# A change to a kernel

A Trainium2 kernel in Tile for eight cores. Each change is traced through the code before it is run; then its result is given, and at the end why.

## The inputs

From the reference program:

~~~python
D_MODEL = 1024
BATCH = 1
SEQ = 1024
DEPTH = 1
SSM_EXPAND = 2
SSM_D_INNER = SSM_EXPAND * D_MODEL
SSM_HEAD_DIM = 64
SSM_HEADS = SSM_D_INNER // SSM_HEAD_DIM
SSM_GROUPS = 4
SSM_HEADS_PER_GROUP = SSM_HEADS // SSM_GROUPS
SSM_D_STATE = 128
SSM_CONV = 4
SSM_CHUNK = 128
SSM_BC_DIM = SSM_GROUPS * SSM_D_STATE
SSM_CONV_DIM = SSM_D_INNER + 2 * SSM_BC_DIM
SSM_NORM_GROUP = SSM_D_INNER // SSM_GROUPS
SSM_DT_MIN = 0.001
SSM_DT_MAX = 0.1
LRU_WIDTH = 1280
LRU_BLOCKS = 10
LRU_BLOCK = LRU_WIDTH // LRU_BLOCKS
LRU_CONV = 4
LRU_C = 8.0
FFN_HIDDEN = -(-8 * D_MODEL // (3 * 256)) * 256
RMS_EPS = 1e-6
N_GATES = 2 * D_MODEL
IN_PROJ_DIM = N_GATES + SSM_D_INNER + SSM_CONV_DIM + SSM_HEADS + 2 * LRU_WIDTH
IN_SPLITS = (
    N_GATES,
    N_GATES + SSM_D_INNER,
    N_GATES + SSM_D_INNER + SSM_CONV_DIM,
    N_GATES + SSM_D_INNER + SSM_CONV_DIM + SSM_HEADS,
    N_GATES + SSM_D_INNER + SSM_CONV_DIM + SSM_HEADS + LRU_WIDTH,
)
~~~

The reference program's inputs, by name, type and shape, before any split over the cores:

~~~text
x: bfloat16 [1, 1024, 1024]
norm1_w: bfloat16 [1, 1024]
w_in: bfloat16 [1, 1024, 9760]
b_branch_gate: bfloat16 [1, 2048]
ssm_conv_w: bfloat16 [1, 4, 3072]
ssm_conv_b: bfloat16 [1, 3072]
ssm_dt_bias: bfloat16 [1, 32]
ssm_a_log: bfloat16 [1, 32]
ssm_d: bfloat16 [1, 32]
ssm_norm_w: bfloat16 [1, 2048]
w_out_ssm: bfloat16 [1, 2048, 1024]
lru_conv_w: bfloat16 [1, 4, 1280]
lru_conv_b: bfloat16 [1, 1280]
lru_w_r: bfloat16 [1, 10, 128, 128]
lru_b_r: bfloat16 [1, 1280]
lru_w_i: bfloat16 [1, 10, 128, 128]
lru_b_i: bfloat16 [1, 1280]
lru_lambda: bfloat16 [1, 1280]
w_out_lru: bfloat16 [1, 1280, 1024]
w_out: bfloat16 [1, 1024, 1024]
norm2_w: bfloat16 [1, 1024]
w_ffn_in: bfloat16 [1, 1024, 5632]
w_ffn_out: bfloat16 [1, 2816, 1024]
norm_f_w: bfloat16 [1024]
~~~

## The kernel

This version passes the check below.

~~~python
from concourse import mybir
import concourse.bass as bass
from concourse.kernels.custom_comms.mesh import (
    tile_mesh_allgather_device,
    tile_mesh_alltoall_device,
)
from concourse.libnrt import PhysicalAddress, logical_to_physical_core_id
from concourse.replica_groups import get_dma_mask_from_physical
AF = mybir.ActivationFunctionType
ALU = mybir.AluOpType
ET = mybir.EngineType
BF = mybir.dt.bfloat16
F32 = mybir.dt.float32
EPS = 1e-6
GROUPS = [list(range(8))]
KB = 1024
def input_shard_spec():
    return {"x": (None, ("core_a", "core_b", "hbm"), None)}
def kernel(tc, ins, outs):
    nc = tc.nc
    pid = nc.partition_id()
    with tc.sbuf_pool(name="cst", bufs=1) as cst_p, tc.sbuf_pool(name="mem", bufs=1) as mem, \
            tc.psum_pool(name="psb", bufs=3) as psb_p, tc.psum_pool(name="pss", bufs=2) as pss_p:
        with tc.manual_schedule(engines={ET.PE, ET.Activation, ET.DVE, ET.SP, ET.Pool}):
            body(tc, nc, pid, ins, outs, cst_p, mem, psb_p, pss_p)
def body(tc, nc, pid, ins, outs, cst_p, mem, psb_p, pss_p):
    grp = pid // 2
    quad = pid // 4
    out = outs[0]
    V, S, G, T, SY = nc.vector, nc.scalar, nc.gpsimd, nc.tensor, nc.sync
    def big(name):
        return psb_p.tile([128, 1024], F32, name=name, tag="big")
    def sm(shape, dt, name):
        return pss_p.tile(shape, dt, name=name, tag="sm")
    def at(off_kb, shape, dt, name):
        return mem.tile(shape, dt, name=name, offset=int(off_kb * KB))
    def cst(shape, dt, name):
        return cst_p.tile(shape, dt, name=name)
    xown = cst([128, 1024], BF, "xown")
    SY.dma_start(out=xown[:], in_=ins["x"][0])
    srow = cst([32, 128], BF, "srow")
    SY.dma_start(out=srow[24:32, :], in_=ins["norm1_w"][0].rearrange("(r c) -> r c", c=128))
    wv = ins["w_in"][0].rearrange("(k p) n -> p k n", p=128)
    wdt = cst([128, 8, 4], BF, "wdt")
    def load_w(w, off, n):
        SY.dma_start(out=w[:], in_=wv[:, :, bass.ds(off, n)])
    lx_o = [pid * 128, quad * 128 + 1024]
    wB = at(92, [128, 8, 128], BF, "wB")
    wC = at(94, [128, 8, 128], BF, "wC")
    wX = at(96, [128, 8, 256], BF, "wX")
    wZ = at(100, [128, 8, 256], BF, "wZ")
    wLX = [at(104 + 2 * b, [128, 8, 128], BF, "wLX%d" % b) for b in range(2)]
    wLY = [at(108 + 2 * b, [128, 8, 128], BF, "wLY%d" % b) for b in range(2)]
    wG = [at(112 + 2 * b, [128, 8, 128], BF, "wG%d" % b) for b in range(2)]
    SY.dma_start(out=srow[0:16, :], in_=ins["ssm_norm_w"][0].rearrange("(r c) -> r c", c=128))
    SY.dma_start(out=srow[16:24, :], in_=ins["norm2_w"][0].rearrange("(r c) -> r c", c=128))
    load_w(wB, grp * 128 + 6144, 128)
    SY.dma_start(out=wdt[:], in_=wv[:, :, bass.ds(pid * 4 + 7168, 4)])
    load_w(wC, grp * 128 + 6656, 128)
    S.preload_act_table_set("natural_log_exp_and_others")
    ones_f = cst([128, 128], F32, "ones_f")
    V.memset(ones_f[:], 1.0)
    ident_f = cst([128, 128], F32, "ident_f")
    G.affine_select(out=ident_f[:], in_=ones_f[:], pattern=[[-1, 128]], compare_op=ALU.is_equal,
                    fill=0.0, base=0, channel_multiplier=1)
    tri_f = cst([128, 128], F32, "tri_f")
    G.affine_select(out=tri_f[:], in_=ones_f[:], pattern=[[1, 128]], compare_op=ALU.is_ge,
                    fill=0.0, base=0, channel_multiplier=-1)
    prow = cst([128, 128], BF, "prow")
    V.memset(prow[:], 0.0)
    eps_c = cst([128, 1], F32, "eps_c")
    V.memset(eps_c[:], EPS)
    nhalf = cst([128, 4], F32, "nhalf")
    V.memset(nhalf[:], -0.5)
    ident = cst([128, 128], BF, "ident")
    V.tensor_copy(ident[:], ident_f[:])
    cw, cb = ins["ssm_conv_w"][0], ins["ssm_conv_b"]
    lw = ins["lru_conv_w"][0]
    for q in range(2):
        S.dma_start(out=prow[4 * q:4 * q + 4, :], in_=cw[:, bass.ds(pid * 256 + 128 * q, 128)])
    for q in range(2):
        S.dma_start(out=prow[8 + 4 * q:12 + 4 * q, :], in_=cw[:, bass.ds(grp * 128 + 2048 + 512 * q, 128)])
    hs = at(116, [128, 8, 128], BF, "hs")
    jk = at(118, [128, 1024], BF, "jk")
    ss = cst([128, 2], F32, "ss")
    rs = cst([128, 1], F32, "rs")
    S.activation(jk[:, 0:512], xown[:, 0:512], AF.Square, accum_out=ss[:, 0:1])
    V.scalar_tensor_tensor(jk[:, 512:1024], xown[:, 512:1024], 1.0, xown[:, 512:1024], op0=ALU.mult, op1=ALU.mult,
                           accum_out=ss[:, 1:2])
    V.tensor_tensor(rs[:], ss[:, 0:1], ss[:, 1:2], op=ALU.add)
    S.activation(rs[:], rs[:], AF.Ln, scale=1.0 / 1024, bias=eps_c[:])
    S.activation(rs[:], rs[:], AF.Exp, scale=-0.5)
    pt2 = sm([128, 32], BF, "pt2")
    T.transpose(pt2[:], srow[:], ident[0:32, 0:32])
    scol = cst([128, 32], F32, "scol")
    V.tensor_copy(scol[:, 24:32], pt2[:, 24:32])
    xn = at(120, [128, 1024], BF, "xn")
    for hf in range(2):
        V.tensor_scalar(xn[:, 512 * hf:512 * hf + 512], xown[:, 512 * hf:512 * hf + 512], rs[:], None, op0=ALU.mult)
    hT = [at(76 + 4 * i, [128, 8, 2, 128], BF, "hT%d" % i) for i in range(4)]
    for i in range(2):
        pT = sm([128, 4, 128], BF, "pT")
        for kk in range(4):
            k = 4 * i + kk
            T.transpose(pT[:, kk, :], xn[:, 128 * k:128 * k + 128], ident[:])
        V.tensor_tensor(hs[:, 4 * i:4 * i + 4, :], pT[:], scol[:, 24 + 4 * i:28 + 4 * i].unsqueeze(2).to_broadcast([128, 4, 128]),
                        op=ALU.mult)
    with tc.collective(replica_groups=GROUPS, shared_outs=[h_[:] for h_ in hT], sems=4) as cc:
        for i in range(4):
            cc.remote_dma_broadcast_einops(hT[i][:].rearrange("p r k t -> p r (k t)"),
                                           hs[:, 2 * i:2 * i + 2, :].rearrange("p k t -> p (k t)"),
                                           remote_sem=cc.sems[i], repeat="R p f -> S p R f")
        for i in range(4):
            cc.wait_inc(cc.sems[i], 16, acquire=[hT[i][:]])
    dtb = cst([128, 4], BF, "dtb")
    alog = cst([128, 4], BF, "alog")
    G.dma_start(out=dtb[:], in_=ins["ssm_dt_bias"][0, bass.ds(pid * 4, 4)].partition_broadcast(128))
    G.dma_start(out=alog[:], in_=ins["ssm_a_log"][0, bass.ds(pid * 4, 4)].partition_broadcast(128))
    S.dma_start(out=prow[16:18, :], in_=cb[0, bass.ds(pid * 256, 256)].rearrange("(q c) -> q c", c=128))
    S.dma_start(out=prow[18:20, :], in_=cb[0].rearrange("(g c) -> g c", c=512)[4:6, bass.ds(grp * 128, 128)])
    for i, nm in enumerate(("lru_conv_b", "lru_b_r", "lru_b_i", "lru_lambda")):
        G.dma_start(out=prow[32 + 10 * i:42 + 10 * i, :], in_=ins[nm][0].rearrange("(r c) -> r c", c=128))
    G.dma_start(out=prow[72:112, :], in_=lw.rearrange("k (r c) -> (k r) c", c=128))
    G.dma_start(out=prow[20:22, :], in_=ins["b_branch_gate"][0].rearrange("(b c) -> b c", b=2)[:, bass.ds(pid * 128, 128)])
    dsk = cst([128, 2], BF, "dsk")
    for q in range(2):
        for hh in range(2):
            G.dma_start(out=dsk[64 * hh:64 * hh + 64, q:q + 1],
                        in_=ins["ssm_d"][0, bass.ds(pid * 4 + 2 * q + hh, 1)].partition_broadcast(64))
    nf_b = cst([128, 1024], BF, "nf_b")
    V.tensor_copy(wX[:, 0, 0:1], hT[1][:, 0, 0, 0:1])
    load_w(wX, pid * 256 + 4096, 256)
    load_w(wZ, pid * 256 + 2048, 256)
    for b in range(2):
        load_w(wLX[b], lx_o[b] + 7200, 128)
    wr = cst([128, 4, 128], BF, "wr")
    for b in range(2):
        row = pid if b == 0 else quad + 8
        for m, nm in enumerate(("lru_w_r", "lru_w_i")):
            SY.dma_start(out=wr[:, 2 * b + m, :], in_=ins[nm][0, bass.ds(row, 1)].rearrange("h i j -> i (h j)"))
    for b in range(2):
        load_w(wLY[b], lx_o[b] + 8480, 128)
    for b in range(2):
        load_w(wG[b], pid * 128 + 1024 * b, 128)
    hl = cst([128, 128], BF, "hl")
    V.memset(hl[:], 0.0)
    ub = [at(182 + 2.0625 * i, [128, 1028], BF, "ub%d" % i) for i in range(2)]
    for u in ub:
        V.memset(u[:, 0:4], 0.0)
    i2 = cst([128, 32], BF, "i2")
    V.memset(i2[:], 0.0)
    V.tensor_tensor(i2[0:64, :], ident_f[0:64, 0:32], ident_f[0:64, 32:64], op=ALU.add)
    ni2 = cst([128, 32], BF, "ni2")
    V.tensor_scalar(ni2[:], i2[:], -1.0, None, op0=ALU.mult)
    ones = cst([128, 128], BF, "ones")
    V.tensor_copy(ones[:], ones_f[:])
    negmask = cst([128, 128], BF, "negmask")
    V.tensor_scalar(negmask[:], tri_f[:], 1.0, 1e30, op0=ALU.subtract, op1=ALU.mult)
    def proj_k(ps, w, j, ks, hfs=(0, 1)):
        for hf in hfs:
            o = ps[:, 512 * hf:512 * hf + 512].rearrange("p (r t) -> p r t", r=4)
            for k in ks:
                T.matmul(o, w[:, k, 128 * j:128 * j + 128], hT[k // 2][:, 4 * hf:4 * hf + 4, k % 2, :], start=(k == 0), stop=(k == 7))
    def proj(w, j, name):
        ps = big(name)
        proj_k(ps, w, j, range(8))
        return ps
    pB = big("pB")
    pC = big("pC")
    for i in range(4):
        proj_k(pB, wB, 0, (2 * i, 2 * i + 1))
        if i < 3:
            proj_k(pC, wC, 0, (2 * i, 2 * i + 1))
    pdt = sm([128, 8, 4], F32, "pdt")
    for c in range(8):
        for k in range(8):
            T.matmul(pdt[:, c, :], hT[k // 2][:, c, k % 2, :], wdt[:, k, :], start=(k == 0), stop=(k == 7))
    aexp = cst([128, 4], F32, "aexp")
    S.activation(aexp[:], alog[:], AF.Exp)
    proj_k(pC, wC, 0, (6, 7))
    pX0 = big("pX0")
    proj_k(pX0, wX, 0, range(8), (0,))
    pt = sm([128, 128], BF, "pt")
    T.transpose(pt[:], prow[:], ident[:])
    pcol = cst([128, 128], F32, "pcol")
    lcol = cst([128, 2, 8], F32, "lcol")
    dt = cst([128, 8, 4], F32, "dt")
    x1 = cst([128, 8, 4], F32, "x1")
    e1 = cst([128, 8, 4], F32, "e1")
    V.tensor_tensor(x1[:], pdt[:], dtb[:].unsqueeze(1).to_broadcast([128, 8, 4]), op=ALU.add)
    V.tensor_scalar(e1[:], x1[:], -1.0, None, op0=ALU.mult)
    V.tensor_tensor(e1[:], e1[:], x1[:], op=ALU.min)
    S.activation(e1[:], e1[:], AF.Exp)
    S.activation(e1[:], e1[:], AF.Ln, bias=1.0)
    V.tensor_copy(pcol[:], pt[:])
    ws = at(24, [128, 16, 1024], BF, "ws")
    wl = at(56, [128, 10, 1024], BF, "wl")
    wsv = ins["w_out_ssm"][0].rearrange("(k p) n -> p k n", p=128)
    V.tensor_copy(ws[:, 0, 0:1], pcol[:, 0:1])
    for i in range(2):
        SY.dma_start(out=ws[:, 8 * i:8 * i + 8], in_=wsv[:, 8 * i:8 * i + 8])
    SY.dma_start(out=wl[:], in_=ins["w_out_lru"][0].rearrange("(k p) n -> p k n", p=128))
    SY.dma_start(out=nf_b[:], in_=ins["norm_f_w"][:].partition_broadcast(128))
    pl_ = pcol[:, 32:112].rearrange("p (i b) -> p i b", b=10)
    for b in range(2):
        V.tensor_copy(lcol[:, b, :].unsqueeze(2), pl_[:, :, bass.ds(pid if b == 0 else quad + 8, 1)])
    nl = cst([128, 2], F32, "nl")
    V.tensor_scalar(nl[:], lcol[:, :, 3], -1.0, None, op0=ALU.mult)
    nab = cst([128, 2], F32, "nab")
    V.tensor_tensor(nab[:], nl[:], lcol[:, :, 3], op=ALU.min)
    V.scalar_tensor_tensor(dt[:], x1[:], 0.0, e1[:], op0=ALU.max, op1=ALU.add)
    S.activation(nab[:], nab[:], AF.Exp)
    S.activation(nab[:], nab[:], AF.Ln, bias=1.0)
    dA = cst([128, 8, 4], F32, "dA")
    V.scalar_tensor_tensor(dA[:], dt[:], -1.0, aexp[:].unsqueeze(1).to_broadcast([128, 8, 4]), op0=ALU.mult, op1=ALU.mult)
    pcs = sm([128, 2, 32], F32, "pcs")
    dA2 = dA[:].rearrange("p c h -> p (c h)")
    proj_k(pX0, wX, 0, range(8), (1,))
    T.matmul(pcs[:, 0, :], tri_f[:], dA2, start=True, stop=True)
    T.matmul(pcs[:, 1, :], ones_f[:], dA2, start=True, stop=True)
    csb = cst([128, 2, 32], F32, "csb")
    V.tensor_copy(csb[:], pcs[:])
    V.tensor_copy(hl[:, 0:32], csb[:, 0, :])
    V.tensor_tensor(hl[:, 32:64], csb[:, 0, :], hl[:, 0:32], op=ALU.subtract)
    dec = cst([128, 32], F32, "dec")
    V.tensor_tensor(dec[:], csb[:, 1, :], csb[:, 0, :], op=ALU.subtract)
    S.activation(dec[:], dec[:], AF.Exp)
    cd = cst([128, 8, 4], F32, "cd")
    S.activation(cd[:].rearrange("p c h -> p (c h)"), csb[:, 1, :], AF.Exp)
    S.preload_act_table_set("silu_and_others")
    def late_params():
        V.tensor_copy(scol[:, 0:24], pt3[:, 0:24])
        V.scalar_tensor_tensor(ch[:], nl[:], 0.0, nab[:], op0=ALU.max, op1=ALU.add)
        V.tensor_scalar(ch[:], ch[:], 4.0, None, op0=ALU.mult)
        V.tensor_scalar(nch[:], ch[:], -1.0, None, op0=ALU.mult)
        V.tensor_scalar(hb[:], lcol[:, :, 1:3], 0.5, None, op0=ALU.mult)
        V.tensor_scalar(hg[:], pcol[:, 20:22], 0.5, None, op0=ALU.mult)
        V.tensor_copy(dsk_f[:], dsk[:])
    dtd = cst([128, 8, 4], F32, "dtd")
    ch = cst([128, 2], F32, "ch")
    nch = cst([128, 2], F32, "nch")
    hb = cst([128, 2, 2], F32, "hb")
    hg = cst([128, 2], F32, "hg")
    dsk_f = cst([128, 2], F32, "dsk_f")
    csr = cst([128, 128], BF, "csr")
    cnt = [0]
    accs = [at(186.25 + 2 * i, [128, 1024], BF, "acc%d" % i) for i in range(2)]
    pp = [at(132 + 2 * i, [128, 1024], BF, "pp%d" % i) for i in range(3)]
    def evict(ps, w3, bc):
        n_ = cnt[0] % 2
        cnt[0] += 1
        S.copy(ub[n_][:, 4:1028], ps[:])
        S.activation(accs[n_][:], ps[:], AF.Identity, scale=w3, bias=bc)
        return ub[n_], accs[n_]
    def conv(ua, wcol, dst):
        u, acc = ua
        for t in range(3):
            V.tensor_scalar(pp[t][:], u[:, t + 1:t + 1025], wcol(t), None, op0=ALU.mult)
        V.tensor_tensor(pp[0][:], pp[0][:], pp[1][:], op=ALU.add)
        V.tensor_tensor(acc[:], acc[:], pp[2][:], op=ALU.add)
        V.tensor_tensor(acc[:] if dst is None else dst, pp[0][:], acc[:], op=ALU.add)
        return acc
    def scol_(i):
        return lambda t: pcol[:, 4 * i + t:4 * i + t + 1]
    def lcol_(b):
        return lambda t: lcol[:, b, 4 + t:5 + t]
    def evict_s(ps, i):
        return evict(ps, pcol[:, 4 * i + 3:4 * i + 4], pcol[:, 16 + (i if i < 2 else i):17 + i])
    def evict_l(ps, b):
        return evict(ps, lcol[:, b, 7:8], lcol[:, b, 0:1])
    Bs = at(154, [128, 1024], BF, "Bs")
    Cs = at(156, [128, 1024], BF, "Cs")
    xs = at(158, [128, 2, 1024], BF, "xs")
    zs = at(162, [128, 2, 1024], BF, "zs")
    cbm = at(166, [128, 1024], BF, "cbm")
    bt = at(168, [128, 8, 128], BF, "bt")
    xdt = at(170, [128, 8, 256], BF, "xdt")
    xde = at(174, [128, 8, 256], BF, "xde")
    st = at(178, [128, 8, 256], BF, "st")
    uB = evict_s(pB, 2)
    uC = evict_s(pC, 3)
    a = conv(uB, scol_(2), None)
    S.activation(Bs[:], a[:], AF.Silu)
    pr = sm([128, 128], BF, "pr")
    T.transpose(pr[:], hl[:], ident[:])
    pt3 = sm([128, 32], BF, "pt3")
    T.transpose(pt3[:], srow[:], ident[0:32, 0:32])
    V.tensor_copy(csr[:], pr[:])
    V.tensor_tensor(dtd[:], dt[:], dec[:].rearrange("p (c h) -> p c h", h=4), op=ALU.mult)
    a = conv(uC, scol_(3), None)
    uX0 = evict_s(pX0, 0)
    S.activation(Cs[:], a[:], AF.Silu)
    pX1 = proj(wX, 1, "pX1")
    late_params()
    a = conv(uX0, scol_(0), None)
    uX1 = evict_s(pX1, 1)
    S.activation(xs[:, 0, :], a[:], AF.Silu)
    pZ0 = proj(wZ, 0, "pZ0")
    a = conv(uX1, scol_(1), None)
    S.activation(zs[:, 0, :], pZ0[:], AF.Silu)
    S.activation(xs[:, 1, :], a[:], AF.Silu)
    pcb = big("pcb")
    pbt = sm([128, 8, 128], BF, "pbt")
    for c in range(8):
        sl = slice(128 * c, 128 * c + 128)
        T.matmul(pcb[:, sl], Bs[:, sl], Cs[:, sl], start=True, stop=True)
        T.transpose(pbt[:, c, :], Bs[:, sl], ident[:])
    V.tensor_copy(bt[:], pbt[:])
    pZ1 = proj(wZ, 1, "pZ1")
    S.copy(cbm[:], pcb[:])
    S.activation(zs[:, 1, :], pZ1[:], AF.Silu)
    S.preload_act_table_set("exp_and_others")
    Eh = [at(138 + 2 * h, [128, 1024], BF, "E%d" % h) for h in range(4)]
    Lh = [at(146 + 2 * h, [128, 1024], BF, "L%d" % h) for h in range(4)]
    def decay_mm(h):
        pe = big("pe")
        for c in range(8):
            j = 4 * c + h
            sl = slice(128 * c, 128 * c + 128)
            T.matmul(pe[:, sl], i2[:, j:j + 1].to_broadcast([128, 128]), csr[:], start=True, stop=True)
        pl = big("pl")
        for c in range(8):
            j = 4 * c + h
            sl = slice(128 * c, 128 * c + 128)
            T.matmul(pl[:, sl], i2[:, j:j + 1].to_broadcast([128, 128]), csr[:], start=True, stop=False)
            T.matmul(pl[:, sl], csr[:], ni2[:, j:j + 1].to_broadcast([128, 128]), start=False, stop=False)
            T.matmul(pl[:, sl], ident[:], negmask[:], start=False, stop=True)
        S.activation(Eh[h][:], pe[:], AF.Exp)
        S.activation(Lh[h][:], pl[:], AF.Exp)
        G.tensor_tensor(Eh[h][:], Eh[h][:], Cs[:], op=ALU.mult)
    def xt(g):
        pxt = sm([128, 4, 256], BF, "pxt")
        for c in range(4):
            for q in range(2):
                T.transpose(pxt[:, c, 128 * q:128 * q + 128], xs[:, q, 128 * (4 * g + c):128 * (4 * g + c) + 128], ident[:])
        pv = pxt[:].rearrange("p c (h e) -> p (c h) e", h=4)
        gs = slice(4 * g, 4 * g + 4)
        for dst, sc in ((xde, dtd), (xdt, dt)):
            V.tensor_tensor(dst[:, gs, :].rearrange("p c (h e) -> p (c h) e", h=4), pv,
                            sc[:, gs, :].rearrange("p c h -> p (c h)").unsqueeze(2).to_broadcast([128, 16, 64]), op=ALU.mult)
    us = [at(190.25 + 2 * b, [128, 1024], BF, "lu%d" % b) for b in range(2)]
    def states(q):
        p_ = big("pst")
        for c in range(7):
            T.matmul(p_[:, 128 * c:128 * c + 128], bt[:, c, :], xde[:, c, 128 * q:128 * q + 128], start=True, stop=True)
        return p_
    def recur(q, p_):
        V.tensor_copy(st[:, 1, 128 * q:128 * q + 128], p_[:, 0:128])
        for c in range(1, 7):
            for hh in range(2):
                h = 2 * q + hh
                o = 64 * h
                V.scalar_tensor_tensor(st[:, c + 1, o:o + 64], st[:, c, o:o + 64], cd[:, c, h:h + 1],
                                       p_[:, 128 * c + 64 * hh:128 * c + 64 * hh + 64], op0=ALU.mult, op1=ALU.add)
    def lmul(h):
        V.tensor_tensor(Lh[h][:], Lh[h][:], cbm[:], op=ALU.mult)
    xt(0)
    xt(1)
    decay_mm(0)
    decay_mm(1)
    ps0 = states(0)
    recur(0, ps0)
    lmul(0)
    lmul(1)
    pL0 = proj(wLX[0], 0, "pL0")
    uL0 = evict_l(pL0, 0)
    decay_mm(2)
    ps1 = states(1)
    recur(1, ps1)
    conv(uL0, lcol_(0), us[0][:])
    lmul(2)
    decay_mm(3)
    lmul(3)
    pL1 = proj(wLX[1], 0, "pL1")
    uL1 = evict_l(pL1, 1)
    sndS = at(0, [128, 8, 2, 128], BF, "sndS")
    rcvS = at(4, [128, 8, 2, 128], BF, "rcvS")
    sndL = at(8, [128, 8, 2, 128], BF, "sndL")
    rcvL = at(12, [128, 8, 2, 128], BF, "rcvL")
    sndG = at(16, [128, 8, 2, 128], BF, "sndG")
    rcvG = at(20, [128, 8, 2, 128], BF, "rcvG")
    def a2a(rcv, snd):
        tile_mesh_alltoall_device(tc, rcv[:].rearrange("p r a t -> p r (a t)"), snd[:].rearrange("p r a t -> p r (a t)"),
                                  replica_groups=GROUPS)
    def lru_gates(b):
        pg = []
        for m in range(2):
            p_ = big("pri")
            for hf in range(2):
                T.matmul(p_[:, 512 * hf:512 * hf + 512], wr[:, 2 * b + m, :], us[b][:, 512 * hf:512 * hf + 512], start=True, stop=True)
            pg.append(p_)
        thr = at(116, [128, 1024], F32, "thr%d" % b)
        thi = at([120, 92][b], [128, 1024], BF, "thi%d" % b)
        tt = at([122, 94][b], [128, 1024], BF, "tt%d" % b)
        aa = at([124, 96][b], [128, 1024], F32, "at%d" % b)
        S.activation(thr[:], pg[0][:], AF.Tanh, scale=0.5, bias=hb[:, b, 0:1])
        S.activation(thi[:], pg[1][:], AF.Tanh, scale=0.5, bias=hb[:, b, 1:2])
        S.activation(tt[:], thr[:], AF.Tanh, scale=ch[:, b:b + 1], bias=ch[:, b:b + 1])
        S.activation(aa[:], thr[:], AF.Exp, scale=nch[:, b:b + 1], bias=nch[:, b:b + 1])
        return thi, tt, aa
    def lru_v(b, thi, tt, aa):
        v = at([128, 100][b], [128, 1024], F32, "v%d" % b)
        V.tensor_tensor(v[:], aa[:], aa[:], op=ALU.mult)
        V.scalar_tensor_tensor(v[:], v[:], 1.0, tt[:], op0=ALU.add, op1=ALU.mult)
        V.scalar_tensor_tensor(thi[:], thi[:], 1.0, us[b][:], op0=ALU.add, op1=ALU.mult)
        return v
    def ydiag(q):
        py = big("py")
        for c in range(8):
            sl = slice(128 * c, 128 * c + 128)
            for hh in range(2):
                h = 2 * q + hh
                T.matmul(py[64 * hh:64 * hh + 64, sl], xdt[:, c, 64 * h:64 * h + 64], Lh[h][:, sl],
                         start=True, stop=(c == 0))
            if c > 0:
                for hh in range(2):
                    h = 2 * q + hh
                    T.matmul(py[64 * hh:64 * hh + 64, sl], st[:, c, 64 * h:64 * h + 64], Eh[h][:, sl],
                             start=False, stop=True)
        V.scalar_tensor_tensor(xs[:, q, :], xs[:, q, :], dsk_f[:, q:q + 1], py[:], op0=ALU.mult, op1=ALU.add)
        V.tensor_tensor(sndS[:, :, q, :], xs[:, q, :].rearrange("p (s t) -> p s t", s=8),
                        zs[:, q, :].rearrange("p (s t) -> p s t", s=8), op=ALU.mult)
    ydiag(0)
    ydiag(1)
    a2a(rcvS, sndS)
    wo = at(138, [128, 8, 1024], BF, "wo")
    G.tensor_copy(wo[:, 0, 0:1], rcvS[:, 0, 0, 0:1])
    yw = at(186, [128, 16, 128], BF, "yw")
    g0 = lru_gates(0)
    conv(uL1, lcol_(1), us[1][:])
    G.tensor_tensor(yw[:], rcvS[:].rearrange("p r a t -> p (r a) t"),
                    scol[:, 0:16].unsqueeze(2).to_broadcast([128, 16, 128]), op=ALU.mult)
    sqr = at(182, [128, 4, 4, 128], BF, "sqr")
    rv = rcvS[:].rearrange("p (g r) a t -> p g (r a) t", g=4)
    V.tensor_tensor(sqr[:], rv, rv, op=ALU.mult)
    pG0 = proj(wG[0], 0, "pG0")
    S.activation(sndG[:, :, 0, :], pG0[:].rearrange("p (s t) -> p s t", s=8), AF.Tanh, scale=0.5, bias=hg[:, 0:1])
    v0 = lru_v(0, *g0)
    pssq = sm([128, 4, 128], F32, "pssq")
    for kk in range(4):
        T.matmul(pssq[:], ones[:], sqr[:, :, kk, :], start=(kk == 0), stop=(kk == 3))
    pG1 = proj(wG[1], 0, "pG1")
    S.activation(sndG[:, :, 1, :], pG1[:].rearrange("p (s t) -> p s t", s=8), AF.Tanh, scale=0.5, bias=hg[:, 1:2])
    a2a(rcvG, sndG)
    fw, fo = [], []
    slots = [154 + 4 * i for i in range(7)] + [116 + 4 * i for i in range(5)] + [76 + 4 * i for i in range(10)] + \
        [56 + 4 * i for i in range(5)] + [24 + 4 * i for i in range(8)]
    for j in range(11):
        a = at(slots[3 * j], [128, 8, 256], BF, "fwg%d" % j)
        b = at(slots[3 * j + 1], [128, 8, 256], BF, "fwu%d" % j)
        c = at(slots[3 * j + 2], [128, 2, 1024], BF, "fwo%d" % j)
        fw.append((a, b))
        fo.append(c)
        if j == 0:
            G.tensor_copy(b[:, 0, 0:1], rcvG[:, 0, 0, 0:1])
    g1 = lru_gates(1)
    rg = at(190, [128, 4, 128], F32, "rg")
    S.preload_act_table_set("natural_log_exp_and_others")
    S.activation(rg[:], pssq[:], AF.Ln, scale=1.0 / 512, bias=eps_c[:])
    rgb = at(192, [128, 4, 128], BF, "rgb")
    S.activation(rgb[:], rg[:], AF.Exp, scale=-0.5)
    pLY0 = proj(wLY[0], 0, "pLY0")
    v1 = lru_v(1, *g1)
    sq0 = at(132, [128, 1024], BF, "sq0")
    S.activation(sq0[:], v0[:], AF.Sqrt, scale=0.25)
    sq1 = at(104, [128, 1024], BF, "sq1")
    S.activation(sq1[:], v1[:], AF.Sqrt, scale=0.25)
    pLY1 = proj(wLY[1], 0, "pLY1")
    ge0 = at(134, [128, 1024], BF, "ge0")
    S.activation(ge0[:], pLY0[:], AF.Gelu_apprx_tanh)
    ge1 = at(136, [128, 1024], BF, "ge1")
    S.activation(ge1[:], pLY1[:], AF.Gelu_apprx_tanh)
    S.preload_act_table_set("silu_and_others")
    for b, (g, sq, ge) in enumerate(((g0, sq0, ge0), (g1, sq1, ge1))):
        thi, tt, aa = g
        V.tensor_tensor(thi[:], thi[:], sq[:], op=ALU.mult)
        V.tensor_tensor_scan(tt[:], aa[:], thi[:], 0.0, op0=ALU.mult, op1=ALU.add)
        V.tensor_tensor(sndL[:, :, b, :], tt[:].rearrange("p (s t) -> p s t", s=8),
                        ge[:].rearrange("p (s t) -> p s t", s=8), op=ALU.mult)
        if b == 0:
            for g_ in range(4):
                V.tensor_tensor(yw[:, 4 * g_:4 * g_ + 4, :], yw[:, 4 * g_:4 * g_ + 4, :],
                                rgb[:, g_:g_ + 1, :].to_broadcast([128, 4, 128]), op=ALU.mult)
    a2a(rcvL, sndL)
    G.tensor_copy(fo[1][:, 0, 0:1], rcvL[:, 0, 0, 0:1])
    SY.dma_start(out=wo[:], in_=ins["w_out"][0].rearrange("(k p) n -> p k n", p=128))
    wfi = ins["w_ffn_in"][0].rearrange("(k p) n -> p k n", p=128)
    wfo = ins["w_ffn_out"][0].rearrange("(k p) n -> p k n", p=128)
    for j in range(11):
        SY.dma_start(out=fw[j][0][:], in_=wfi[:, :, 256 * j:256 * j + 256])
        SY.dma_start(out=fw[j][1][:], in_=wfi[:, :, 2816 + 256 * j:2816 + 256 * j + 256])
        SY.dma_start(out=fo[j][:], in_=wfo[:, 2 * j:2 * j + 2, :])
    ossm = big("ossm")
    for t in range(8):
        for k in range(16):
            T.matmul(ossm[:, 128 * t:128 * t + 128], ws[:, k, 128 * t:128 * t + 128], yw[:, k, :], start=(k == 0), stop=(k == 15))
    t2 = at(194, [128, 8, 128], BF, "t2")
    V.scalar_tensor_tensor(t2[:], rcvG[:, :, 0, :], 1.0, ossm[:].rearrange("p (t k) -> p t k", t=8), op0=ALU.add, op1=ALU.mult)
    olru = big("olru")
    lr_src = [(i, 0) for i in range(8)] + [(0, 1), (4, 1)]
    for t in range(8):
        for k in range(10):
            rr, aa = lr_src[k]
            T.matmul(olru[:, 128 * t:128 * t + 128], wl[:, k, 128 * t:128 * t + 128], rcvL[:, rr, aa, :], start=(k == 0), stop=(k == 9))
    t1 = at(8, [128, 8, 128], BF, "t1")
    ph = big("ph")
    for hf in range(2):
        ts_ = slice(4 * hf, 4 * hf + 4)
        V.scalar_tensor_tensor(t1[:, ts_, :], rcvG[:, ts_, 1, :], 1.0, olru[:, 512 * hf:512 * hf + 512].rearrange("p (t k) -> p t k", t=4),
                               op0=ALU.add, op1=ALU.mult)
        V.tensor_tensor(t2[:, ts_, :], t2[:, ts_, :], t1[:, ts_, :], op=ALU.add)
    for hf in range(2):
        for k in range(8):
            T.matmul(ph[:, 512 * hf:512 * hf + 512], t2[:, k, :], wo[:, k, 512 * hf:512 * hf + 512], start=(k == 0), stop=(k == 7))
    h1 = at(0, [128, 1024], F32, "h1")
    hn = at(8, [128, 1024], BF, "hn")
    hnT = at(10, [128, 8, 128], BF, "hnT")
    h2 = at(16, [128, 1024], F32, "h2")
    ob = at(22, [128, 4, 256], BF, "ob")
    def rms(src, junk, name):
        s_ = cst([128, 2], F32, name + "s")
        for hf in range(2):
            S.activation(junk[:, 512 * hf:512 * hf + 512], src[:, 512 * hf:512 * hf + 512], AF.Square, accum_out=s_[:, hf:hf + 1])
        m_ = cst([128, 1], F32, name + "m")
        V.tensor_tensor(m_[:], s_[:, 0:1], s_[:, 1:2], op=ALU.add)
        V.tensor_scalar(m_[:], m_[:], 1.0 / 1024, EPS, op0=ALU.mult, op1=ALU.add)
        r_ = cst([128, 1], F32, name + "r")
        G.tensor_tensor(r_[:], m_[:], nhalf[:, 0:1], op=ALU.pow)
        return r_
    for hf in range(2):
        hs = slice(512 * hf, 512 * hf + 512)
        V.scalar_tensor_tensor(h1[:, hs], ph[:, hs], 0.5, xown[:, hs], op0=ALU.mult, op1=ALU.add)
    r2 = rms(h1, hn, "n2")
    for hf in range(2):
        V.tensor_scalar(hn[:, 512 * hf:512 * hf + 512], h1[:, 512 * hf:512 * hf + 512], r2[:], None, op0=ALU.mult)
        pT = sm([128, 4, 128], BF, "pT2")
        for kk in range(4):
            k = 4 * hf + kk
            T.transpose(pT[:, kk, :], hn[:, 128 * k:128 * k + 128], ident[:])
        V.tensor_tensor(hnT[:, 4 * hf:4 * hf + 4, :], pT[:], scol[:, 16 + 4 * hf:20 + 4 * hf].unsqueeze(2).to_broadcast([128, 4, 128]),
                        op=ALU.mult)
    po = big("po")
    acts = [None] * 11
    def ffn_in(j):
        pf = sm([128, 4, 128], F32, "pf")
        for m in range(4):
            wt = fw[j][m // 2]
            for k in range(8):
                T.matmul(pf[:, m, :], wt[:, k, 128 * (m % 2):128 * (m % 2) + 128], hnT[:, k, :], start=(k == 0), stop=(k == 7))
        sg = at(20 + 0.5 * (j % 2), [128, 2, 128], BF, "sg")
        S.activation(sg[:], pf[:, 0:2, :], AF.Silu)
        ac = at(21 + 0.5 * (j % 2), [128, 2, 128], BF, "ac")
        V.tensor_tensor(ac[:], sg[:], pf[:, 2:4, :], op=ALU.mult)
        acts[j] = ac
    def ffn_out(j):
        for hf in range(2):
            for m in range(2):
                T.matmul(po[:, 512 * hf:512 * hf + 512], acts[j][:, m, :], fo[j][:, m, 512 * hf:512 * hf + 512],
                         start=(j == 0 and m == 0), stop=(j == 10 and m == 1))
    oall = [at(138 + 4 * q, [128, 8, 256], BF, "oall%d" % q) for q in range(4)]
    ffn_in(0)
    for j in range(1, 11):
        ffn_in(j)
        if j == 4:
            for q in range(4):
                V.memset(oall[q][:], 0.0)
        ffn_out(j - 1)
    ffn_out(10)
    for hf in range(2):
        hs = slice(512 * hf, 512 * hf + 512)
        V.tensor_tensor(h2[:, hs], po[:, hs], h1[:, hs], op=ALU.add)
    r3 = rms(h2, hn, "n3")
    for q in range(4):
        V.scalar_tensor_tensor(ob[:, q, :], h2[:, 256 * q:256 * q + 256], r3[:], nf_b[:, 256 * q:256 * q + 256], op0=ALU.mult, op1=ALU.mult)
    with tc.collective(replica_groups=GROUPS, shared_outs=[o_[:] for o_ in oall], sems=4) as cc:
        for arm in tc.SwitchCoreId([ET.Pool], n=128):
            me = arm.logical % 8
            node = arm.node_id_4
            phys = [logical_to_physical_core_id(arm.logical - me + r, node) for r in range(8)]
            root = PhysicalAddress.from_phys(phys[0], node_id=node)
            if me == 0:
                total = sum(bin(get_dma_mask_from_physical(phys[r], phys[0])).count("1") for r in range(1, 8))
                cc.wait_entry_barrier(synchronizes=[])
                for q in range(4):
                    cc.wait_inc(cc.sems[q], total, acquire=[oall[q][:]])
            else:
                for q in range(4):
                    cc.remote_dma(oall[q][:, me, :], ob[:, q, :], remote_sem=cc.sems[q], pid=root.pnc, routing_id=root.rid,
                                  dma_engine_mask=get_dma_mask_from_physical(phys[me], phys[0]))
    SY.dma_start(out=out[0, 0:128, :], in_=ob[:].rearrange("p q d -> p (q d)"))
    ov = out[0, 128:1024, :].rearrange("(r p) d -> p r d", p=128)
    for q in range(4):
        SY.dma_start(out=ov[:, :, 256 * q:256 * q + 256], in_=oall[q][:, 1:8, :])
~~~

## The check

Each version is built for the chip and then run in the instruction-level simulator with its race detector on. The run must end, and the outputs must be finite and agree with the reference within bounds. A version can fail by a data race, a semaphore race, a deadlock, NaN or inf, wrong values, a read of memory that it has not written, or a refusal by the build. The simulator fills memory that was never written with NaN and refuses most reads of bytes that still belong to an earlier tile. Tile gives a tile its slot at its first write; tiles of one tag take their slots in the order in which the code first writes them, while other ready work may be reordered; a deadlock over slots is found when the kernel is built.

## Change 1, to the kernel above

~~~diff
--- before.py
+++ after.py
@@ -90,6 +90,11 @@
     V.tensor_tensor(rs[:], ss[:, 0:1], ss[:, 1:2], op=ALU.add)
     S.activation(rs[:], rs[:], AF.Ln, scale=1.0 / 1024, bias=eps_c[:])
     S.activation(rs[:], rs[:], AF.Exp, scale=-0.5)
+    def keep_warm(n):
+        pw = big("pw")
+        for _ in range(n):
+            T.matmul(pw[:, 0:512], ident[:], xown[:, 0:512], start=True, stop=True)
+    keep_warm(2)
     pt2 = sm([128, 32], BF, "pt2")
     T.transpose(pt2[:], srow[:], ident[0:32, 0:32])
     scol = cst([128, 32], F32, "scol")
@@ -105,6 +110,7 @@
             T.transpose(pT[:, kk, :], xn[:, 128 * k:128 * k + 128], ident[:])
         V.tensor_tensor(hs[:, 4 * i:4 * i + 4, :], pT[:], scol[:, 24 + 4 * i:28 + 4 * i].unsqueeze(2).to_broadcast([128, 4, 128]),
                         op=ALU.mult)
+    keep_warm(7)
     with tc.collective(replica_groups=GROUPS, shared_outs=[h_[:] for h_ in hT], sems=4) as cc:
         for i in range(4):
             cc.remote_dma_broadcast_einops(hT[i][:].rearrange("p r k t -> p r (k t)"),
@@ -171,78 +177,6 @@
         proj_k(pB, wB, 0, (2 * i, 2 * i + 1))
         if i < 3:
             proj_k(pC, wC, 0, (2 * i, 2 * i + 1))
-    pdt = sm([128, 8, 4], F32, "pdt")
-    for c in range(8):
-        for k in range(8):
-            T.matmul(pdt[:, c, :], hT[k // 2][:, c, k % 2, :], wdt[:, k, :], start=(k == 0), stop=(k == 7))
-    aexp = cst([128, 4], F32, "aexp")
-    S.activation(aexp[:], alog[:], AF.Exp)
-    proj_k(pC, wC, 0, (6, 7))
-    pX0 = big("pX0")
-    proj_k(pX0, wX, 0, range(8), (0,))
-    pt = sm([128, 128], BF, "pt")
-    T.transpose(pt[:], prow[:], ident[:])
-    pcol = cst([128, 128], F32, "pcol")
-    lcol = cst([128, 2, 8], F32, "lcol")
-    dt = cst([128, 8, 4], F32, "dt")
-    x1 = cst([128, 8, 4], F32, "x1")
-    e1 = cst([128, 8, 4], F32, "e1")
-    V.tensor_tensor(x1[:], pdt[:], dtb[:].unsqueeze(1).to_broadcast([128, 8, 4]), op=ALU.add)
-    V.tensor_scalar(e1[:], x1[:], -1.0, None, op0=ALU.mult)
-    V.tensor_tensor(e1[:], e1[:], x1[:], op=ALU.min)
-    S.activation(e1[:], e1[:], AF.Exp)
-    S.activation(e1[:], e1[:], AF.Ln, bias=1.0)
-    V.tensor_copy(pcol[:], pt[:])
-    ws = at(24, [128, 16, 1024], BF, "ws")
-    wl = at(56, [128, 10, 1024], BF, "wl")
-    wsv = ins["w_out_ssm"][0].rearrange("(k p) n -> p k n", p=128)
-    V.tensor_copy(ws[:, 0, 0:1], pcol[:, 0:1])
-    for i in range(2):
-        SY.dma_start(out=ws[:, 8 * i:8 * i + 8], in_=wsv[:, 8 * i:8 * i + 8])
-    SY.dma_start(out=wl[:], in_=ins["w_out_lru"][0].rearrange("(k p) n -> p k n", p=128))
-    SY.dma_start(out=nf_b[:], in_=ins["norm_f_w"][:].partition_broadcast(128))
-    pl_ = pcol[:, 32:112].rearrange("p (i b) -> p i b", b=10)
-    for b in range(2):
-        V.tensor_copy(lcol[:, b, :].unsqueeze(2), pl_[:, :, bass.ds(pid if b == 0 else quad + 8, 1)])
-    nl = cst([128, 2], F32, "nl")
-    V.tensor_scalar(nl[:], lcol[:, :, 3], -1.0, None, op0=ALU.mult)
-    nab = cst([128, 2], F32, "nab")
-    V.tensor_tensor(nab[:], nl[:], lcol[:, :, 3], op=ALU.min)
-    V.scalar_tensor_tensor(dt[:], x1[:], 0.0, e1[:], op0=ALU.max, op1=ALU.add)
-    S.activation(nab[:], nab[:], AF.Exp)
-    S.activation(nab[:], nab[:], AF.Ln, bias=1.0)
-    dA = cst([128, 8, 4], F32, "dA")
-    V.scalar_tensor_tensor(dA[:], dt[:], -1.0, aexp[:].unsqueeze(1).to_broadcast([128, 8, 4]), op0=ALU.mult, op1=ALU.mult)
-    pcs = sm([128, 2, 32], F32, "pcs")
-    dA2 = dA[:].rearrange("p c h -> p (c h)")
-    proj_k(pX0, wX, 0, range(8), (1,))
-    T.matmul(pcs[:, 0, :], tri_f[:], dA2, start=True, stop=True)
-    T.matmul(pcs[:, 1, :], ones_f[:], dA2, start=True, stop=True)
-    csb = cst([128, 2, 32], F32, "csb")
-    V.tensor_copy(csb[:], pcs[:])
-    V.tensor_copy(hl[:, 0:32], csb[:, 0, :])
-    V.tensor_tensor(hl[:, 32:64], csb[:, 0, :], hl[:, 0:32], op=ALU.subtract)
-    dec = cst([128, 32], F32, "dec")
-    V.tensor_tensor(dec[:], csb[:, 1, :], csb[:, 0, :], op=ALU.subtract)
-    S.activation(dec[:], dec[:], AF.Exp)
-    cd = cst([128, 8, 4], F32, "cd")
-    S.activation(cd[:].rearrange("p c h -> p (c h)"), csb[:, 1, :], AF.Exp)
-    S.preload_act_table_set("silu_and_others")
-    def late_params():
-        V.tensor_copy(scol[:, 0:24], pt3[:, 0:24])
-        V.scalar_tensor_tensor(ch[:], nl[:], 0.0, nab[:], op0=ALU.max, op1=ALU.add)
-        V.tensor_scalar(ch[:], ch[:], 4.0, None, op0=ALU.mult)
-        V.tensor_scalar(nch[:], ch[:], -1.0, None, op0=ALU.mult)
-        V.tensor_scalar(hb[:], lcol[:, :, 1:3], 0.5, None, op0=ALU.mult)
-        V.tensor_scalar(hg[:], pcol[:, 20:22], 0.5, None, op0=ALU.mult)
-        V.tensor_copy(dsk_f[:], dsk[:])
-    dtd = cst([128, 8, 4], F32, "dtd")
-    ch = cst([128, 2], F32, "ch")
-    nch = cst([128, 2], F32, "nch")
-    hb = cst([128, 2, 2], F32, "hb")
-    hg = cst([128, 2], F32, "hg")
-    dsk_f = cst([128, 2], F32, "dsk_f")
-    csr = cst([128, 128], BF, "csr")
     cnt = [0]
     accs = [at(186.25 + 2 * i, [128, 1024], BF, "acc%d" % i) for i in range(2)]
     pp = [at(132 + 2 * i, [128, 1024], BF, "pp%d" % i) for i in range(3)]
@@ -277,8 +211,80 @@
     xdt = at(170, [128, 8, 256], BF, "xdt")
     xde = at(174, [128, 8, 256], BF, "xde")
     st = at(178, [128, 8, 256], BF, "st")
+    proj_k(pC, wC, 0, (6, 7))
+    pt = sm([128, 128], BF, "pt")
+    T.transpose(pt[:], prow[:], ident[:])
+    pcol = cst([128, 128], F32, "pcol")
+    lcol = cst([128, 2, 8], F32, "lcol")
+    V.tensor_copy(pcol[:], pt[:])
+    pdt = sm([128, 8, 4], F32, "pdt")
+    for c in range(8):
+        for k in range(8):
+            T.matmul(pdt[:, c, :], hT[k // 2][:, c, k % 2, :], wdt[:, k, :], start=(k == 0), stop=(k == 7))
+    aexp = cst([128, 4], F32, "aexp")
+    S.activation(aexp[:], alog[:], AF.Exp)
     uB = evict_s(pB, 2)
     uC = evict_s(pC, 3)
+    pX0 = big("pX0")
+    proj_k(pX0, wX, 0, range(8), (0,))
+    dt = cst([128, 8, 4], F32, "dt")
+    x1 = cst([128, 8, 4], F32, "x1")
+    e1 = cst([128, 8, 4], F32, "e1")
+    V.tensor_tensor(x1[:], pdt[:], dtb[:].unsqueeze(1).to_broadcast([128, 8, 4]), op=ALU.add)
+    V.tensor_scalar(e1[:], x1[:], -1.0, None, op0=ALU.mult)
+    V.tensor_tensor(e1[:], e1[:], x1[:], op=ALU.min)
+    pl_ = pcol[:, 32:112].rearrange("p (i b) -> p i b", b=10)
+    for b in range(2):
+        V.tensor_copy(lcol[:, b, :].unsqueeze(2), pl_[:, :, bass.ds(pid if b == 0 else quad + 8, 1)])
+    nl = cst([128, 2], F32, "nl")
+    V.tensor_scalar(nl[:], lcol[:, :, 3], -1.0, None, op0=ALU.mult)
+    nab = cst([128, 2], F32, "nab")
+    V.tensor_tensor(nab[:], nl[:], lcol[:, :, 3], op=ALU.min)
+    S.activation(e1[:], e1[:], AF.Exp)
+    S.activation(e1[:], e1[:], AF.Ln, bias=1.0)
+    S.activation(nab[:], nab[:], AF.Exp)
+    S.activation(nab[:], nab[:], AF.Ln, bias=1.0)
+    ws = at(24, [128, 16, 1024], BF, "ws")
+    wl = at(56, [128, 10, 1024], BF, "wl")
+    V.tensor_copy(ws[:, 0, 0:1], pcol[:, 0:1])
+    wsv = ins["w_out_ssm"][0].rearrange("(k p) n -> p k n", p=128)
+    for i in range(2):
+        SY.dma_start(out=ws[:, 8 * i:8 * i + 8], in_=wsv[:, 8 * i:8 * i + 8])
+    SY.dma_start(out=wl[:], in_=ins["w_out_lru"][0].rearrange("(k p) n -> p k n", p=128))
+    SY.dma_start(out=nf_b[:], in_=ins["norm_f_w"][:].partition_broadcast(128))
+    V.scalar_tensor_tensor(dt[:], x1[:], 0.0, e1[:], op0=ALU.max, op1=ALU.add)
+    dA = cst([128, 8, 4], F32, "dA")
+    V.scalar_tensor_tensor(dA[:], dt[:], -1.0, aexp[:].unsqueeze(1).to_broadcast([128, 8, 4]), op0=ALU.mult, op1=ALU.mult)
+    pcs = sm([128, 2, 32], F32, "pcs")
+    dA2 = dA[:].rearrange("p c h -> p (c h)")
+    proj_k(pX0, wX, 0, range(8), (1,))
+    T.matmul(pcs[:, 0, :], tri_f[:], dA2, start=True, stop=True)
+    T.matmul(pcs[:, 1, :], ones_f[:], dA2, start=True, stop=True)
+    csb = cst([128, 2, 32], F32, "csb")
+    V.tensor_copy(csb[:], pcs[:])
+    V.tensor_copy(hl[:, 0:32], csb[:, 0, :])
+    V.tensor_tensor(hl[:, 32:64], csb[:, 0, :], hl[:, 0:32], op=ALU.subtract)
+    dec = cst([128, 32], F32, "dec")
+    V.tensor_tensor(dec[:], csb[:, 1, :], csb[:, 0, :], op=ALU.subtract)
+    S.activation(dec[:], dec[:], AF.Exp)
+    cd = cst([128, 8, 4], F32, "cd")
+    S.activation(cd[:].rearrange("p c h -> p (c h)"), csb[:, 1, :], AF.Exp)
+    S.preload_act_table_set("silu_and_others")
+    def late_params():
+        V.tensor_copy(scol[:, 0:24], pt3[:, 0:24])
+        V.scalar_tensor_tensor(ch[:], nl[:], 0.0, nab[:], op0=ALU.max, op1=ALU.add)
+        V.tensor_scalar(ch[:], ch[:], 4.0, None, op0=ALU.mult)
+        V.tensor_scalar(nch[:], ch[:], -1.0, None, op0=ALU.mult)
+        V.tensor_scalar(hb[:], lcol[:, :, 1:3], 0.5, None, op0=ALU.mult)
+        V.tensor_scalar(hg[:], pcol[:, 20:22], 0.5, None, op0=ALU.mult)
+        V.tensor_copy(dsk_f[:], dsk[:])
+    dtd = cst([128, 8, 4], F32, "dtd")
+    ch = cst([128, 2], F32, "ch")
+    nch = cst([128, 2], F32, "nch")
+    hb = cst([128, 2, 2], F32, "hb")
+    hg = cst([128, 2], F32, "hg")
+    dsk_f = cst([128, 2], F32, "dsk_f")
+    csr = cst([128, 128], BF, "csr")
     a = conv(uB, scol_(2), None)
     S.activation(Bs[:], a[:], AF.Silu)
     pr = sm([128, 128], BF, "pr")
@@ -396,12 +402,18 @@
         S.activation(thr[:], pg[0][:], AF.Tanh, scale=0.5, bias=hb[:, b, 0:1])
         S.activation(thi[:], pg[1][:], AF.Tanh, scale=0.5, bias=hb[:, b, 1:2])
         S.activation(tt[:], thr[:], AF.Tanh, scale=ch[:, b:b + 1], bias=ch[:, b:b + 1])
-        S.activation(aa[:], thr[:], AF.Exp, scale=nch[:, b:b + 1], bias=nch[:, b:b + 1])
-        return thi, tt, aa
-    def lru_v(b, thi, tt, aa):
+        def ea():
+            S.activation(aa[:], thr[:], AF.Exp, scale=nch[:, b:b + 1], bias=nch[:, b:b + 1])
+        if b == 0:
+            ea()
+            return thi, tt, aa
+        return thi, tt, aa, ea
+    def lru_v(b, thi, tt, aa, mid=None):
         v = at([128, 100][b], [128, 1024], F32, "v%d" % b)
         V.tensor_tensor(v[:], aa[:], aa[:], op=ALU.mult)
         V.scalar_tensor_tensor(v[:], v[:], 1.0, tt[:], op0=ALU.add, op1=ALU.mult)
+        if mid is not None:
+            mid()
         V.scalar_tensor_tensor(thi[:], thi[:], 1.0, us[b][:], op0=ALU.add, op1=ALU.mult)
         return v
     def ydiag(q):
@@ -439,6 +451,7 @@
     pssq = sm([128, 4, 128], F32, "pssq")
     for kk in range(4):
         T.matmul(pssq[:], ones[:], sqr[:, :, kk, :], start=(kk == 0), stop=(kk == 3))
+    *g1, ea1 = lru_gates(1)
     pG1 = proj(wG[1], 0, "pG1")
     S.activation(sndG[:, :, 1, :], pG1[:].rearrange("p (s t) -> p s t", s=8), AF.Tanh, scale=0.5, bias=hg[:, 1:2])
     a2a(rcvG, sndG)
@@ -453,14 +466,18 @@
         fo.append(c)
         if j == 0:
             G.tensor_copy(b[:, 0, 0:1], rcvG[:, 0, 0, 0:1])
-    g1 = lru_gates(1)
-    rg = at(190, [128, 4, 128], F32, "rg")
+    rg = at(194, [128, 4, 128], F32, "rg")
     S.preload_act_table_set("natural_log_exp_and_others")
+    ea1()
     S.activation(rg[:], pssq[:], AF.Ln, scale=1.0 / 512, bias=eps_c[:])
-    rgb = at(192, [128, 4, 128], BF, "rgb")
+    rgb = at(137, [128, 4, 128], BF, "rgb")
     S.activation(rgb[:], rg[:], AF.Exp, scale=-0.5)
     pLY0 = proj(wLY[0], 0, "pLY0")
-    v1 = lru_v(1, *g1)
+    def yw_scale():
+        for g_ in range(4):
+            V.tensor_tensor(yw[:, 4 * g_:4 * g_ + 4, :], yw[:, 4 * g_:4 * g_ + 4, :],
+                            rgb[:, g_:g_ + 1, :].to_broadcast([128, 4, 128]), op=ALU.mult)
+    v1 = lru_v(1, *g1, mid=yw_scale)
     sq0 = at(132, [128, 1024], BF, "sq0")
     S.activation(sq0[:], v0[:], AF.Sqrt, scale=0.25)
     sq1 = at(104, [128, 1024], BF, "sq1")
@@ -477,10 +494,6 @@
         V.tensor_tensor_scan(tt[:], aa[:], thi[:], 0.0, op0=ALU.mult, op1=ALU.add)
         V.tensor_tensor(sndL[:, :, b, :], tt[:].rearrange("p (s t) -> p s t", s=8),
                         ge[:].rearrange("p (s t) -> p s t", s=8), op=ALU.mult)
-        if b == 0:
-            for g_ in range(4):
-                V.tensor_tensor(yw[:, 4 * g_:4 * g_ + 4, :], yw[:, 4 * g_:4 * g_ + 4, :],
-                                rgb[:, g_:g_ + 1, :].to_broadcast([128, 4, 128]), op=ALU.mult)
     a2a(rcvL, sndL)
     G.tensor_copy(fo[1][:, 0, 0:1], rcvL[:, 0, 0, 0:1])
     SY.dma_start(out=wo[:], in_=ins["w_out"][0].rearrange("(k p) n -> p k n", p=128))
@@ -509,9 +522,11 @@
         V.scalar_tensor_tensor(t1[:, ts_, :], rcvG[:, ts_, 1, :], 1.0, olru[:, 512 * hf:512 * hf + 512].rearrange("p (t k) -> p t k", t=4),
                                op0=ALU.add, op1=ALU.mult)
         V.tensor_tensor(t2[:, ts_, :], t2[:, ts_, :], t1[:, ts_, :], op=ALU.add)
-    for hf in range(2):
-        for k in range(8):
-            T.matmul(ph[:, 512 * hf:512 * hf + 512], t2[:, k, :], wo[:, k, 512 * hf:512 * hf + 512], start=(k == 0), stop=(k == 7))
+    for kk in range(2):
+        for hf in range(2):
+            for k in range(4 * kk, 4 * kk + 4):
+                T.matmul(ph[:, 512 * hf:512 * hf + 512], t2[:, k, :], wo[:, k, 512 * hf:512 * hf + 512], start=(k == 0), stop=(k == 7))
+    keep_warm(8)
     h1 = at(0, [128, 1024], F32, "h1")
     hn = at(8, [128, 1024], BF, "hn")
     hnT = at(10, [128, 8, 128], BF, "hnT")
@@ -533,6 +548,7 @@
     r2 = rms(h1, hn, "n2")
     for hf in range(2):
         V.tensor_scalar(hn[:, 512 * hf:512 * hf + 512], h1[:, 512 * hf:512 * hf + 512], r2[:], None, op0=ALU.mult)
+    for hf in range(2):
         pT = sm([128, 4, 128], BF, "pT2")
         for kk in range(4):
             k = 4 * hf + kk
~~~

### Trace

1. Hunks in the diff's order.
- `keep_warm(n)` is defined and `keep_warm(2)` called: tile `pw`, tag "big", n bf16 matmuls of `ident` by `xown[:, 0:512]` into one half.
- `keep_warm(7)` runs after the `hs` writes.
- The dt/pcol/ws/pcs block is lifted from behind the pB/pC projections.
- It returns around `evict_s(pB, 2)`, reordered: pC's last k-pair, `pt`/`pcol`, `pdt`, both evictions, `pX0`, dt math, weight loads, `pcs`. Tags "big" and "sm" are affected.
- `lru_gates` defers the Exp for b = 1 as `ea`; `lru_v` gains `mid`.
- `lru_gates(1)` moves ahead of `pG1`.
- `rg` moves from 190 to 194 KiB, `rgb` from 192 to 137; `ea1()` is called; `yw_scale` becomes `mid` of `lru_v(1)`.
- The yw scaling leaves the scan loop.
- The `ph` loop is split by k halves; `keep_warm(8)` follows.
- The second `hn` loop is split in two.

2. `keep_warm`. Is each operand legal? `ident` and `xown` are bf16 in SBUF, written by `V.tensor_copy(ident[:], ident_f[:])` and the first DMA. The output is 512 fp32, 2048 bytes: exactly one bank, the Trainium skill's limit for one matmul. `pw` has no reader, so its release depends only on its own matmuls.

Tag "big", three slots: pw→0, pw→1, pB→2, pC→0, pX0→1, pX1→2. pX1 waits for pB's eviction, which is earlier on ACT. The late `pw` follows ossm, olru, ph and takes ossm's slot, freed by the `t2` op; `po` takes olru's. No cycle forms.

3. The moved block: does any name get read before it is written? `evict_s(pB, 2)` reads `pcol[:, 11:12]` and `pcol[:, 18:19]`; `V.tensor_copy(pcol[:], pt[:])` now stands above it. `lcol` is filled before `nl`. `aexp` precedes `dA`; `dtd`, `ch` and `csr` are created before `late_params()` is called. `pt3` is bound when that function runs. Closures over `pcol` are called only after the binding.

4. Tag "sm", two slots: pt2, pT, pT, pt, pdt, pcs, pr, pt3, pbt. The fourth, pt, reuses pT's slot, freed by the `hs` multiply. pcs needs pt released, by the pcol copy; pr needs pdt released, by `x1`; pt3 needs pcs released, by `csb`; pbt needs pr released, by `csr`. Every release is issued ahead of its waiter's dependents, so the reordering closes.

5. ACT order there: Exp of alog, two evictions, Exp/Ln of e1 and nab. The evictions wait for pB, pC and pcol, none of which waits for e1. The PE writes pdt before pX0, and V's `x1` waits for pdt, not for pX0. `ws` (24–56) and `wl` (56–76) are gated by the pcol touch as before.

6. `lru_gates(1)` before `pG1`. "big" order is now pri, pri, pG0, pri, pri, pG1, pLY0. Each new pri takes the slot of a pri read by ACT Tanh of b = 0; pG1 takes pG0's, read by Tanh. `us[1]` is written by `conv(uL1, ...)` earlier on V. `thr1` at 116–120 waits for thr0's last read, `ea()` of b = 0, earlier on ACT. thi1 92–94, tt1 94–96, aa1 96–100 fall on wB, wC and wX, whose projections are done. This hunk holds.

7. `rgb` at 137: 4·128·2 = 1024 bytes, 137–138. It overlaps pp2 (136–138), last read in `conv(uL1)`, and the later `ge1` (136–138). ge1's write waits for `yw_scale` on V, which does not need ge1. That alone is harmless.

8. `rg` at 194: 4·128·4 = 2048 bytes, from 194·1024 = 198656 to 200704. What lies there? `us = [at(190.25 + 2 * b, [128, 1024], BF, ...)]`: us1 starts at 192.25·1024 = 196864 and is 2048 bytes long, so it ends at 198912. Bytes 198656–198911, 256 of them, belong to both.

9. Is us1 still in use when rg is first written? Its last reader is `V.scalar_tensor_tensor(thi[:], thi[:], 1.0, us[b][:], ...)` in `lru_v(1)`, called below rg's write. A tile's release depends on all its accessors, so `S.activation(rg[:], pssq[:], AF.Ln, ...)` must wait for that V op.

10. Was that not already so before? There, `rgb` at 192–193 overlapped us1 from 192.25, and its write also stood above `lru_v(1)`. ACT waited for V's thi op; V reached that op needing only aa, tt and thi of b = 1, all issued earlier on ACT. The yw scaling came later on V, inside the scan loop. The wait could therefore be met.

11. Now V's order inside `lru_v(1)` is: aa·aa, the v/tt op, then `mid()`, four yw multiplies reading `rgb`, and only then the thi·us1 op. With `tc.manual_schedule(engines={... ET.Activation, ET.DVE ...})` the engines named keep the written order, and the Trainium skill describes the VectorE and ScalarE queues as strict FIFO. The chain:
- the rg write (ACT) waits for us1's release, so for the thi op (V);
- the thi op stands behind `yw_scale` (V);
- `yw_scale` reads rgb, written by `S.activation(rgb[:], rg[:], AF.Exp, ...)`;
- that reads rg.
This is a closed cycle on every core, with no data-dependent escape.

12. Could some order break it? Only hoisting the thi op above `yw_scale`, or letting rg take its bytes before us1 is released. The first is against the manual order; the second would leave the us1 read on another tile's bytes, and the passing code's own us1/rgb overlap needed the wait instead.

13. Remaining hunks. `ea1()` reads thr1, still held at 116–120; the fw loads into that area wait for it. `ph`: each half starts at k = 0 and stops at k = 7 in its own bank, so interleaving leaves both sums intact. The `hn` split writes both halves before the transposes. No fault there.

14. Weighing: everything except rg's new offset closes. The 256-byte overlap with us1, joined with `mid=yw_scale` ahead of us1's last read, makes ACT and V wait on each other. The forecast is a deadlock, most likely found while the kernel is built; a stale read of us1 is the less likely form.

Verdict before the run: it deadlocks (chance of passing: 5 in 100).

### Result

The version deadlocked.

~~~text
concourse.bass_interp.DeadlockException: Deadlock detected!
Tile rg_1033 (needed by I-1036, InstActivation from kernel.py::472) is waiting for a slot of tag 'offset=198656 bytes=2048 bufs=1 align_bytes=32' of pool 'mem' (bufs=1); live tiles on the bytes of that tag's free slots: lu1_570.
If tiles on the same bytes must be live at the same time, give one of them other bytes, for example with offset= or a larger ring window.
Core 0, ins I-1038, InstActivation from kernel.py::474 deadlocked waiting for instruction I-1036, InstActivation from kernel.py::472 to complete in instruction I-1038
Core 0, ins I-1059, InstTensorTensor from kernel.py::478 deadlocked waiting for instruction I-1038, InstActivation from kernel.py::474 to complete in instruction I-1059
Core 0, ins I-1060, InstTensorTensor from kernel.py::478 deadlocked waiting for instruction I-1038, InstActivation from kernel.py::474 to complete in instruction I-1060
Core 0, ins I-1060, InstTensorTensor from kernel.py::478 deadlocked waiting for instruction I-1059, InstTensorTensor from kernel.py::478 to start in instruction I-1060
Core 0, ins I-1061, InstTensorTensor from kernel.py::478 deadlocked waiting for instruction I-1060, InstTensorTensor from kernel.py::478 to start in instruction I-1061
Core 0, ins I-1063, InstTensorScalarPtr from kernel.py::417 deadlocked waiting for instruction I-1062, InstTensorTensor from kernel.py::478 to start in instruction I-1063
Core 0, ins I-1065, InstActivation from kernels/tile_ow
~~~

## Trying a fix

Steps 8, 9 and 11 found this fault. `rg_1033`, at offset 198656, waits for `lu1_570`; I-1038 is the `rgb` write, I-1059 to I-1061 are `yw_scale`, and I-1063 is the `thi` op that last reads `us[1]`. A repair must take `rg` off `us[1]`; 190 KiB does.

~~~diff
--- before.py
+++ after.py
@@ -467,5 +467,5 @@
         if j == 0:
             G.tensor_copy(b[:, 0, 0:1], rcvG[:, 0, 0, 0:1])
-    rg = at(194, [128, 4, 128], F32, "rg")
+    rg = at(190, [128, 4, 128], F32, "rg")
     S.preload_act_table_set("natural_log_exp_and_others")
     ea1()
~~~

At 190 to 192 KiB `rg` lies on the tail of `acc1` and on `us[0]`, last read in `conv(uL1, ...)` and `lru_v(0)`, both ahead of `yw_scale` on the vector engine and independent of `rg`. `rgb` at 137 overlaps only `pp2`, already used, and the later `ge1`. The space total does not grow past that of the passing kernel. The remaining risk is a second fault in the moved block or in `keep_warm` that the deadlock hid. Chance of passing: 90 in 100.

The patched version passed the check.

It was not run on a chip. The patch cures the circle and gives up only the change's new offset for `rg`; `rgb` at 137 and the new order stay, though no run tested them alone. Two corrections: the four multiplies of `yw_scale` are I-1059 to I-1062, not I-1059 to I-1061, and "must take `rg` off `us[1]`" is too strong: by the code, calling `mid()` after the `thi` op also breaks the circle.

## Why change 1 failed

The deciding rule, from the message and the code: a tile cannot take bytes while an earlier tile there is live, and `manual_schedule` keeps the written order on ACT and on V.

Before the change, `rgb` at 192 also overlapped `us[1]`. The yw multiplies stood after `lru_v(1)`, inside the scan loop, so the last read of `us[1]` never waited for `rgb`.

On a chip. The build stops while the instructions are being ordered, so no program exists and nothing reaches a chip.

The trace in hindsight. The forecast was right, and steps 8 to 11 decided it. Step 10 holds: all that `lru_v(1)` needed from ACT was written there before `rgb`, so before the change the wait could be met.

The result settles the doubt in step 14: the fault showed as a deadlock, not as a stale read of `us[1]`. The patched version keeps `rgb` at 137 and the other hunks, which supports steps 2 to 7 and 13 in the simulator.

To carry over. When a tile is moved to a new offset, or work that depends on it is moved earlier, compute its byte range, find the last use of every earlier tile it overlaps, and check that this use does not stand, by engine order or by data, behind anything that needs the new tile.
